# A change to a kernel

A Trainium2 kernel in raw Bass. Each change is traced through the code before it is run; then its result is given, and at the end why.

## The inputs

From the reference program:

~~~python
D_MODEL = 1024
BATCH = 1
SEQ = 256
DEPTH = 1
DEC_BATCH = 8
DEC_SEQ = 4
PAST_LEN = 2048
PAGE_SIZE = 128
A_HEADS = 8
A_HEAD_DIM = 64
A_WIDTH = A_HEADS * A_HEAD_DIM
DILATED = ((128, 1), (512, 4), (2048, 16))
WIN_MAX = max(w for w, _ in DILATED)
QB = 128
POOL_WINDOWS = (2, 4, 8, 16)
POOL_GROUPS = len(POOL_WINDOWS)
B_WIDTH = D_MODEL - A_WIDTH
POOL_GROUP_DIM = B_WIDTH // POOL_GROUPS
POOL_STATE = max(POOL_WINDOWS) - 1
MIX_IN = 3 * A_WIDTH + B_WIDTH
MIX_OUT = A_WIDTH + B_WIDTH
N_MEM = 256
X_HEADS = 4
X_HEAD_DIM = D_MODEL // X_HEADS
X_WIDTH = X_HEADS * X_HEAD_DIM
N_EXPERTS = 32
TOP_K = 4
D_FF = D_MODEL
SWIGLU_LIMIT = 7.0
SWIGLU_ALPHA = 1.702
MOE_BLOCK = 128
N_BUCKETS = 32
REL_MAX_DIST = WIN_MAX
RMS_EPS = 1e-6
NEG = -1e30
kernel_name = 'hybrid_dilated_pool_moe_decode_step'
_drawn_inputs = setup_inputs
def setup_inputs(seed: int = 0) -> dict:
    key = jax.random.key(seed)
    ks = iter(jax.random.split(key, 32))
    def nrm(shape, scale=1.0):
        return jax.random.normal(next(ks), shape, jnp.float32) * scale
    def gain(shape):
        return 1.0 + nrm(shape, 0.05)
    lb = min(WIN_MAX, PAST_LEN)
    return {
        'x_prompt': nrm((BATCH, SEQ, D_MODEL)),
        'x_sample': nrm((DEC_BATCH, DEC_SEQ, D_MODEL)),
        'cache_k_win': nrm((DEPTH, DEC_BATCH, lb, A_HEADS, A_HEAD_DIM)),
        'cache_v_win': nrm((DEPTH, DEC_BATCH, lb, A_HEADS, A_HEAD_DIM)),
        'state_pool': nrm((DEPTH, DEC_BATCH, POOL_STATE, B_WIDTH)),
        'cache_mem_k': nrm((DEPTH, DEC_BATCH, N_MEM, X_HEADS, X_HEAD_DIM)),
        'cache_mem_v': nrm((DEPTH, DEC_BATCH, N_MEM, X_HEADS, X_HEAD_DIM)),
        'mem_prompt': nrm((BATCH, N_MEM, D_MODEL)),
        'rel_bias': nrm((N_BUCKETS, A_HEADS), 0.5),
        'g_mix': gain((DEPTH, D_MODEL)),
        'w_in': nrm((DEPTH, D_MODEL, MIX_IN), D_MODEL ** -0.5),
        'w_pool': nrm((DEPTH, POOL_GROUPS, POOL_GROUP_DIM, POOL_GROUP_DIM), POOL_GROUP_DIM ** -0.5),
        'pool_scale': gain((DEPTH, B_WIDTH)),
        'w_out': nrm((DEPTH, MIX_OUT, D_MODEL), MIX_OUT ** -0.5),
        'g_mem': gain((DEPTH, D_MODEL)),
        'g_x': gain((DEPTH, D_MODEL)),
        'w_xq': nrm((DEPTH, D_MODEL, X_WIDTH), D_MODEL ** -0.5),
        'w_xk': nrm((DEPTH, D_MODEL, X_WIDTH), D_MODEL ** -0.5),
        'w_xv': nrm((DEPTH, D_MODEL, X_WIDTH), D_MODEL ** -0.5),
        'w_xo': nrm((DEPTH, X_WIDTH, D_MODEL), X_WIDTH ** -0.5),
        'g_ff': gain((DEPTH, D_MODEL)),
        'w_router': nrm((DEPTH, D_MODEL, N_EXPERTS), D_MODEL ** -0.5),
        'b_router': nrm((DEPTH, N_EXPERTS), 0.01),
        'w_gate_up': nrm((DEPTH, N_EXPERTS, D_MODEL, 2 * D_FF), D_MODEL ** -0.5),
        'b_gate_up': nrm((DEPTH, N_EXPERTS, 2 * D_FF), 0.01),
        'w_down': nrm((DEPTH, N_EXPERTS, D_FF, D_MODEL), D_FF ** -0.5),
        'b_down': nrm((DEPTH, N_EXPERTS, D_MODEL), 0.01),
        'g_final': gain((D_MODEL,)),
    }
def setup_inputs(seed=0):
    import zlib
    import numpy as np
    out = dict(_drawn_inputs(seed))
    spreads = {}
    factors = {'g_x': 3.142, 'b_gate_up': 8.0, 'b_down': 8.0}
    for name, (base, spread) in spreads.items():
        noise = np.random.default_rng([zlib.crc32(name.encode()), seed]).standard_normal(out[name].shape)
        drawn = base * np.exp(spread * noise) if base else spread * noise
        out[name] = __import__('jax').numpy.asarray(drawn.astype(out[name].dtype))
    for name, factor in factors.items():
        out[name] = (out[name] * factor).astype(out[name].dtype)
    return out
~~~

## The kernel

This version passes the check below. Parts that the changes do not touch are left out, as marked.

~~~python
import math
from contextlib import ExitStack
import concourse.bass as bass
import numpy as np
from concourse import mybir
P = 128
D = 1024
KC = D // P
SEQ, DEC_B, DEC_T = 256, 8, 4
NS = DEC_B * DEC_T
T = SEQ + NS
TOK = [(0, P), (P, P), (SEQ, NS)]
PAST = 2048
HEADS, HD = 8, 64
AW = HEADS * HD
NMEM, XH, XHD = 256, 4, 256
POOLW = (2, 4, 8, 16)
STATE = max(POOLW) - 1
# ... lines 19 to 25 left out
NEG = -1e30
EPS = 1e-6
BUCKETS = 32
TOEP = 384
# ... lines 30 to 45 left out
    toep = bias_rows(dist, np.where(ok, np.log(np.maximum(count, 1)), NEG))
    p = np.arange(P)
    far = 3 * (p // 4) + p % 4
    window = [bias_rows(512 - 4 * p, np.where(p % 4 == 0, math.log(2.0), 0.0)),
              bias_rows(2048 - 16 * far, np.where(p % 4 < 3, 0.0, NEG))]
# ... lines 51 to 53 left out
    fresh = [bias_rows(t - key_t, 0.0) for t in range(DEC_T)]
    kb, kt = np.arange(NS)[:, None] // DEC_T, np.arange(NS)[:, None] % DEC_T
    qb, qt = np.arange(NS)[None, :] // DEC_T, np.arange(NS)[None, :] % DEC_T
# ... lines 57 to 60 left out
    own = ((p[:, None] // 32 == p[:, None] // 8 % 4) & (p[:, None] % 8 == col[None, :] // HD)).astype(np.float32)
    diag = np.concatenate([own, (p[:, None] // 32 == np.arange(DEC_T)[None, :]).astype(np.float32)], 1)
# ... lines 63 to 78 left out
def build(nc, i, o):
    f32, bf16, u32, i32 = mybir.dt.float32, mybir.dt.bfloat16, mybir.dt.uint32, mybir.dt.int32
    ALU, ACT, AX = mybir.AluOpType, mybir.ActivationFunctionType, mybir.AxisListType
    ds = bass.ds
    ctx = ExitStack()
    with ctx:
        def sb(name, shape, dt=f32):
            return ctx.enter_context(nc.sbuf_tensor(name, shape, dt))
        def sem(name):
            return ctx.enter_context(nc.semaphore(name))
        toep_dram = nc.dram_tensor("toep_dram", (P, HEADS, TOEP), f32, kind="Internal").ap()
        wide = sb("wide", [P, KC, 2 * D])
        slim = sb("slim", [P, KC, D])
        x = sb("x", [P, 3, D])
        hn = sb("hn", [P, 3, D])
# ... lines 94 to 99 left out
        ident = sb("ident", [P, P])
# ... lines 101 to 103 left out
        gff = sb("gff", [P, KC])
        small = sb("small", [P, 440])
        eps = sb("eps", [P, 1])
        meansq = sb("meansq", [P, 41])
# ... lines 108 to 116 stand in the diff
        vn = att[:, 3072:4608].rearrange("p (t n) -> p t n", n=AW)
        qkvn = att[:, 0:4608].rearrange("p (c t n) -> p c t n", c=3, n=AW)
        qT = att[:, 4608:5760].rearrange("p (c n) -> p c n", n=T)
        kT = att[:, 5760:6912].rearrange("p (c n) -> p c n", n=T)
        UP = STATE + SEQ
        uP = att[:, 6912:6912 + 4 * UP].rearrange("p (g n) -> p g n", n=UP)
        bias = att[:, 8000:10048].rearrange("p (h n) -> p h n", n=SEQ)
        mvf = mv[:, :, :].rearrange("p t n -> p (t n)")
        dT = mvf[:, 0:1152].rearrange("p (g n) -> p g n", n=T)
# ... lines 126 to 128 left out
        mkTf = mkT[:, :, :].rearrange("p k n -> p (k n)")
        cb = mkTf[0:33, 0:TOEP + 10 * P]
        rb = mkTf[0:33, 1300:1308]
        wr = mkTf[:, 0:256].rearrange("p (k n) -> p k n", n=EXPERTS)
        before = mkTf[:, 256:384]
        rbrep = att[0:33, 4608:5632].rearrange("p (h n) -> p h n", n=P)
        state = scr[0:DEC_B * STATE, 1024:1536]
        wpool = scr[:, 1536:2048].rearrange("p (g n) -> p g n", n=P)
# ... lines 137 to 142 left out
        S_ = [small[:, 128 * s:128 * s + 96].rearrange("p (k t h) -> p k t h", k=3, t=DEC_T) for s in range(2)]
        bs = att[:, 10048:10048 + 64]
        bsw = sb("bsw", [P, 3, DEC_T, HEADS])
        bfr = sb("bfr", [NS, DEC_B, DEC_T, HEADS])
# ... lines 147 to 151 left out
        mx = small[:, 256:288]
        gm = small[:, 288:320]
        zs = small[:, 320:352]
        zz = small[:, 352:384]
# ... lines 156 to 164 stand in the diff
        xown = hn[:, 0:2, :].rearrange("p t n -> p (t n)")[:, 0:D + 16]
        px = att[:, 4096:4352]
        pxT = att[:, 4608:5120].rearrange("p (m b n) -> p m b n", m=2, n=32)
        xkept = [wf[:, 12288 + 1024 * s:13312 + 1024 * s] for s in range(2)]
# ... lines 169 to 202 left out
        TURN = 7
# ... lines 204 to 206 left out
        def add(*name):
            jobs.append(name)
        for t in range(3):
            for h in range(2):
                add("tr1", t, h)
        for c in range(4):
# ... lines 213 to 229 stand in the diff
        add("s", 0, 0), add("s", 0, 1)
        FILL = {(b, lot): [] for b in range(DEC_B) for lot in range(2)}
        for t in range(2):
            for h in range(2):
                FILL[0, t].append(("trm", t, h))
        for n, (t, h) in enumerate([(0, 0), (0, 1), (1, 0), (1, 1)]):
# ... lines 236 to 258 stand in the diff
                add("trck", b, m, 0), add("trck", b, m, 1)
        for t in range(3):
            add("tr2", t, 0), add("tr2", t, 1)
        for c in range(8):
# ... lines 263 to 287 left out
        bank_full = [sem(f"bank_full{b}") for b in range(TURN)]
        bank_free = [sem(f"bank_free{b}") for b in range(TURN)]
        def place(name):
            n = number[name]
            return n % TURN, n // TURN
        def take(pe, *name):
            b, use = place(name)
            if use:
                pe.wait_ge(bank_free[b], use)
            return bank[b], bank_full[b]
        def product(eng, *name):
            b, use = place(name)
            eng.wait_ge(bank_full[b], use + 1)
            return bank[b], bank_free[b]
        def read_out(eng, *name):
            b, use = place(name)
            eng.wait_ge(bank_free[b], use + 1)
        loaded = {}
        def load(eng, name, out, in_):
            eng.dma_start(out, in_).then_inc(loaded[name], 16)
        for n in ("x0", "x1", "x2", "rel", "cbias", "cfresh", "cfirst", "ident", "before", "iota", "gcol", "wr",
                  "state", "wpool", "pscale", "toep", "mem", "expert", "diag", "xdiag", "braw0", "braw1", "braw2", "brow", "bdn",
                  "gfin"):
            loaded[n] = sem(f"loaded_{n}")
# ... lines 312 to 315 left out
        w_read = sem("w_read")
        slim_used = sem("slim_used")
        out_used = sem("out_used")
        k_in = [sem("k_in0"), sem("k_in1")]
        v_in = sem("v_in")
        late_k, late_v = sem("late_k"), sem("late_v")
        ck_in = [sem(f"ck_in{s}") for s in range(4)]
# ... lines 323 to 328 stand in the diff
        pooled = sem("pooled")
        summed = sem("summed")
        expd = sem("expd")
        scaled = sem("scaled")
        scored = sem("scored")
# ... lines 334 to 346 left out
        qrows_in = sem("qrows_in")
        qparts_in = sem("qparts_in")
# ... lines 349 to 353 left out
        stored = {n: sem(f"stored_{n}") for n in ("copies", "kv", "pool", "mk", "mv", "y")}
# ... lines 355 to 371 left out
        KEEP = PAST - DEC_T
# ... lines 373 to 381 left out
        SLIM = ["w_xk", "w_xv", "w_out", "w_xq", "w_xo"]
# ... lines 383 to 386 left out
        def _(sp):
            for t, (t0, n) in enumerate(TOK):
                src = i["x_prompt"][0, t0:t0 + n, :] if t < 2 else i["x_sample"].rearrange("b t d -> (b t) d")
# ... lines 390 to 402 left out
            def copy(n):
                for _ in range(n):
                    dst, src = pieces.pop(0)
                    sp.dma_start(dst, src).then_inc(stored["copies"], 16)
            def slim_round(r):
                if r and r != 3:
                    b, use = place(SLIM_LAST[r - 1])
                    sp.wait_ge(bank_full[b], use + 1)
                src = wch(SLIM[r])
                for n, k in enumerate(LEAVES if r == 3 else range(KC)):
# ... lines 413 to 441 stand in the diff
                    sp.wait_ge(scored, b)
                    window(kwin[(b + 1) % 2], i["cache_k_win"], b + 1, k_in[(b + 1) % 2])
                if b in ROUND_AT:
# ... lines 445 to 448 left out
                sp.wait_ge(bank_full[bb], use + 1)
                window(vwin, i["cache_v_win"], b, v_in)
            copy(COPIES.pop(0))
            sp.wait_ge(scored, DEC_B)
            def cache_mem(dst, name, b, s):
                sp.dma_start(dst, i[name][0, b].rearrange("(p m) h d -> p m (h d)", p=P)).then_inc(s, 16)
# ... lines 455 to 522 left out
            for c, t in enumerate(LAST):
                n = TOK[t][1]
                sp.wait_ge(fin, c + 1)
                dst = o["y_prompt"][0, TOK[t][0]:TOK[t][0] + n, :] if t < 2 else o["y_sample"].rearrange("b t d -> (b t) d")
                sp.dma_start(dst, xout[t][0:n, :]).then_inc(stored["y"], 16)
            sp.wait_ge(stored["y"], 48)
            sp.wait_ge(stored["copies"], 16 * 4 * DEC_B)
        @block.gpsimd
        def _(pool):
            step = [0]
            def link(ins):
                step[0] += 1
# ... lines 535 to 540 stand in the diff
                pool.dma_start(gff[16 * a:16 * a + 16, :], gff_rows[a], allow_slow_non_contiguous=True).then_inc(gff_in, 16)
            for h in range(HEADS):
                read_out(pool, "toep", h)
# ... lines 544 to 560 stand in the diff
                    if b == 3:
                        for t in range(2):
                            for h in range(2):
                                read_out(pool, "mk", t, h)
                        pool.dma_start(o["mem_k_prompt"][0, 0].rearrange("(p t) h d -> p t (h d)", p=P),
                                       hn[:, 0:2, :]).then_inc(stored["mk"], 16)
# ... lines 567 to 569 left out
            pool.dma_start(o["mem_v_prompt"][0, 0].rearrange("(p t) h d -> p t (h d)", p=P), mv[:, :, :]).then_inc(stored["mv"], 16)
            for s in range(3):
                pool.wait_ge(loaded[f"braw{s}"], 16)
# ... lines 573 to 581 left out
            b_, use = place(("pvxt", 1))
# ... lines 583 to 600 left out
            b_, use = place(("xo", 1, 1))
# ... lines 602 to 615 left out
        def _(act):
            A = nc.scalar.activation
            step = [0]
            def link(ins):
                step[0] += 1
                ins.then_inc(act_done, 1)
                act.wait_ge(act_done, step[0])
            def root(col, n, src, junk, wait_eps=False):
                link(A(junk, src, ACT.Square, accum_out=meansq[0:n, col:col + 1]))
                A(stat[0:n, col:col + 1], meansq[0:n, col:col + 1], ACT.Sqrt, bias=eps[0:n, :], scale=1.0 / D).then_inc(squares, 1)
            act.wait_ge(consts, 2)
            for t, (t0, n) in enumerate(TOK):
                act.wait_ge(loaded[f"x{t}"], 16)
                root(t, n, x[0:n, t, :], hn[0:n, t, :])
            def rows_out(t):
                for c in range(3):
                    ps, s = product(act, "qkv", t, c)
                    A(qkvn[:, c, t, :], ps[:, :], ACT.Copy, scale=HD ** -0.5 if c == 0 else 1.0).then_inc(s, 1)
            for c in range(4):
                ps, s = product(act, "u", c)
                A(uP[:, c, STATE:UP], ps[:, 0:SEQ], ACT.Copy)
                link(A(unew[:, c, :], ps[:, SEQ:T], ACT.Copy))
                A(uS[:, c, :, STATE:US], ps[:, SEQ:T].rearrange("p (b t) -> p b t", t=DEC_T), ACT.Copy).then_inc(s, 1)
# ... lines 639 to 671 stand in the diff
                for h in range(2):
                    A(lg[u % 2][:, h, 0:nk], lg[u % 2][:, h, 0:nk], ACT.Exp, bias=stat[:, 8 + 4 * (u % 2) + h:9 + 4 * (u % 2) + h],
                      accum_out=stat[:, 10 + 4 * (u % 2) + h:11 + 4 * (u % 2) + h]).then_inc(expd, 1)
            def unit_pt(u):
                w = 2 * P * (UNITS[u][1] + 1)
                ps, s = product(act, "pt", u)
                A(pT[u % 2].rearrange("p c n -> p (c n)")[:, 0:w], ps[:, 0:w], ACT.Copy).then_inc(s, 1)
            def unit_out(u):
# ... lines 680 to 688 stand in the diff
                if kind == "trm":
                    for c in range(4):
                        ins = A(ta[:, 4 * h + c, P * t:P * t + P], ps[:, P * c:P * c + P], ACT.Copy,
                                scale=gcol[:, 1, 4 * h + c:4 * h + c + 1])
                    ins.then_inc(s, 1)
                elif kind == "mk":
                    A(hn[:, t, 512 * h:512 * h + 512], ps[:, :], ACT.Copy).then_inc(s, 1)
                elif kind == "trmk":
                    A(mkT[:, 4 * h:4 * h + 4, P * t:P * t + P], ps[:, :].rearrange("p (c n) -> p c n", n=P), ACT.Copy).then_inc(s, 1)
                else:
                    A(mv[:, t, 512 * h:512 * h + 512], ps[:, :], ACT.Copy).then_inc(s, 1)
            def sample_exp(b):
                act.wait_ge(shifted, b + 1)
                A(pr[:, :, :, :], pp[:, :, :, :], ACT.Exp).then_inc(sexp, 1)
            def sample_out(b):
# ... lines 704 to 737 stand in the diff
            act.wait_ge(stored["pool"], 48)
            for t, (t0, n) in enumerate(TOK):
                if t == 1:
# ... lines 741 to 744 left out
            def keys_in(b):
                for m in range(2):
                    ps, s = product(act, "trck", b, m, 0)
                    A(ktm[b % 2][:, 0:4, P * m:P * m + P], ps[:, :].rearrange("p (c n) -> p c n", n=P), ACT.Copy).then_inc(s, 1)
            act.wait_ge(stored["kv"], 64)
# ... lines 750 to 753 left out
            def prompt_exp(u):
# ... lines 755 to 758 left out
                b_, _ = place(("xs", u))
# ... lines 760 to 835 left out
        def _(dve):
            V = nc.vector
            step = [0]
            def link(ins):
                step[0] += 1
                ins.then_inc(dve_done, 1)
                dve.wait_ge(dve_done, step[0])
# ... lines 843 to 851 left out
            def norm(col, n, src, dst, count):
                inverse_root(col, n, count)
                V.tensor_scalar(dst, src, stat[0:n, col:col + 1], None, ALU.mult).then_inc(normed, 1)
# ... lines 855 to 885 left out
            for g, w in enumerate(POOLW):
# ... lines 887 to 900 left out
                dve.sem_inc(pooled, 1)
            dve.wait_ge(qrows_in, 1)
# ... lines 903 to 905 left out
            for c in (1, 2):
                r = slice(NS * c, NS * c + NS)
                link(V.tensor_tensor(qrows[r, :], qrows[r, :], qparts[r, :], ALU.subtract))
# ... lines 909 to 919 stand in the diff
                if u >= 2:
                    b_, use = place(("pt", u - 2))
                    dve.wait_ge(bank_full[b_], use + 1)
                for h in range(2):
                    ps, s = product(dve, "s", u, h)
                    V.tensor_tensor(lg[u % 2][:, h, 0:nk], ps[:, 0:nk], bias[:, 2 * hp + h, SEQ - nk:SEQ], ALU.add).then_inc(s, 1)
                for h in range(2):
                    read_out(dve, "s", u, h)
                    c = 8 + 4 * (u % 2) + h
                    V.tensor_reduce(stat[:, c:c + 1], lg[u % 2][:, h, 0:nk], AX.X, ALU.max, negate=True).then_inc(summed, 1)
            def share(u, n, nk):
                c = 10 + 4 * (u % 2)
# ... lines 932 to 943 stand in the diff
                V.tensor_tensor(pp[:, 0:3, :, :].rearrange("p k t h -> p k (t h)"), s.rearrange("p k t h -> p k (t h)"),
                                gm.unsqueeze(1).broadcast_to([P, 3, 32]), ALU.subtract)
                link(V.tensor_tensor(pp[0:NS, 3, :, :].rearrange("p t h -> p (t h)"), bfr[:, b, :, :].rearrange("p t h -> p (t h)"),
                                     gm[0:NS, :], ALU.subtract))
                dve.sem_inc(shifted, 1)
            def sums(b):
                dve.wait_ge(sexp, b + 1)
                V.tensor_reduce(zs, pr[:, :, :, :].rearrange("p k t h -> p (t h) k"), AX.X, ALU.add).then_inc(zpart, 1)
            def shares(b):
                dve.wait_ge(zall, b + 1)
                link(V.reciprocal(zz, zz))
                V.tensor_tensor(pr[:, :, :, :].rearrange("p k t h -> p k (t h)"), pr[:, :, :, :].rearrange("p k t h -> p k (t h)"),
                                zz.unsqueeze(1).broadcast_to([P, 4, 32]), ALU.mult).then_inc(prob, 1)
            def keep(b):
                if b:
                    b_, use = place(("pvt", b - 1))
                    dve.wait_ge(bank_full[b_], use + 1)
                else:
# ... lines 962 to 990 stand in the diff
                dve.wait_ge(bank_full[b_], use + 1)
            link(V.memset(qm, 0.0))
            def residual(name, t, halves=(0, 1)):
                if t < 2:
                    n = P
                    for h in halves:
                        ps, s = product(dve, name, t, h)
                        dst = x[0:n, t, 512 * h:512 * h + 512]
                        V.tensor_tensor(dst, dst, ps[0:n, :], ALU.add).then_inc(s, 1)
                    return
                ps, s = product(dve, name, 2)
                for part in range(2):
                    for h in range(2):
                        dst = x[0:NS, 2, 512 * h:512 * h + 512]
# ... lines 1005 to 1025 left out
            def xmax(u):
                if u >= 2:
                    b_, use = place(("xpt", u - 2))
# ... lines 1029 to 1193 left out
        def _(pe):
# ... lines 1195 to 1234 left out
            ins.then_inc(s, 1)
            pe.wait_ge(loaded["state"], 16)
            ps, s = take(pe, "state")
            ns = DEC_B * STATE
# ... lines 1239 to 1252 stand in the diff
            for c in range(4):
                ins = TR(ps[0:STATE, P * c:P * c + P], uP[:, c, UP - STATE:UP], ident[:, :])
            ins.then_inc(s, 1)
            ps, s = take(pe, "uts")
# ... lines 1257 to 1262 stand in the diff
                    ins = M(tk[c][0][:, :], ta[:, k, P:2 * P], wide[:, k, 512 * c:512 * c + 512], start=k == 0, stop=k == KC - 1)
                    if k == KC - 1:
# ... lines 1265 to 1288 stand in the diff
                for h in range(2):
                    ps, s = take(pe, "s", u, h)
                    r = slice(64 * h, 64 * h + 64)
                    M(ps[:, 0:nk], qT[r, hp, P * qt:P * qt + P], kT[r, hp, 0:nk], start=True, stop=True).then_inc(s, 1)
# ... lines 1293 to 1295 left out
            def turned(u):
                hp, qt = UNITS[u]
                pe.wait_ge(scaled, u + 1)
                ps, s = take(pe, "pt", u)
                for h in range(2):
                    for c in range(qt + 1):
                        z = P * ((qt + 1) * h + c)
                        ins = TR(ps[:, z:z + P], lg[u % 2][:, h, P * c:P * c + P], ident[:, :])
                ins.then_inc(s, 1)
            def unit_values(u):
                hp, qt = UNITS[u]
                read_out(pe, "pt", u)
                ps, s = take(pe, "o", u)
                for h in range(2):
                    for c in range(qt + 1):
                        hd = 64 * (2 * hp + h)
                        ins = M(ps[64 * h:64 * h + 64, 0:P], vn[:, c, hd:hd + 64], pT[u % 2][:, (qt + 1) * h + c, :], start=c == 0, stop=c == qt)
                ins.then_inc(s, 1)
# ... lines 1314 to 1362 left out
            def values(b):
                pe.wait_ge(prob, b + 1)
                pe.wait_ge(v_in, 64 * (b + 1))
                pe.wait_ge(late_v, b + 1)
                ps, s = take(pe, "pv", b)
                flat = pr[:, :, :, :].rearrange("p k t h -> p k (t h)")
                for k, kind in enumerate((2, 0, 1, 3)):
                    for t in range(DEC_T):
                        g = slice(32 * t, 32 * t + 32)
                        if kind == 3:
                            ins = M(ps[g, :], flat[0:NS, 3, :], vn[0:NS, 2, :], start=False, stop=True, tile_position=(0, 32 * t))
                        else:
                            ins = M(ps[g, :], flat[:, kind, :], vwin[:, 8 if kind == 2 else 4 * kind + t, :], start=k == 0, stop=False)
                ins.then_inc(s, 1)
            def turn_values(b):
                read_out(pe, "pv", b)
                ps, s = take(pe, "pvt", b)
# ... lines 1380 to 1409 stand in the diff
            values(DEC_B - 1)
            rows_times("out", 1, tb, P, P)
            turn_values(DEC_B - 1)
# ... lines 1413 to 1685 left out
    ins = {n: nc.dram_tensor(f"in_{n}", a.shape, _mybir.dt.from_np(a.dtype), kind="ExternalInput").ap() for n, a in arrays.items()}
# ... lines 1687 to 1690 left out
~~~

## The check

Each version is built for the chip and then run in the instruction-level simulator with its race detector on. The run must end, and the outputs must be finite and agree with the reference within bounds. A version can fail by a data race, a semaphore race, a deadlock, NaN or inf, wrong values, a read of memory that it has not written, or a refusal by the build. The simulator fills memory that was never written with NaN and refuses most reads of bytes that still belong to an earlier tile. The race detector takes semaphore waits and drains, with what follows from them, as order. Queue order serves between TensorE's matmuls and transposes, except in the row-tile case below; on another engine it does not order a compute instruction's write after an earlier compute instruction's read, whatever the distance. It also counts as data races, when nothing orders them, two engines on one PSUM bank and 32-partition quadrant, reads included; two matmuls from different row tiles of one tiling mode into one bank and quadrant; and two Pool instructions in which different Q7 cores both read or both write the same 16 partitions, the cores being counted from each operand's start partition. A wait on an engine's compute instruction covers its earlier compute instructions. Most reads of SBUF or PSUM bytes last written under another tensor's name are refused, padding included.

## Change 1, to the kernel above

~~~diff
--- before.py
+++ after.py
@@ -108,9 +108,13 @@
         idx = sb("idx", [P, 3, 8], u32)
         most = sb("most", [1, 1], i32)
         wf = wide[:, :, :].rearrange("p k n -> p (k n)")
+        slimf = slim[:, :, :].rearrange("p k n -> p (k n)")
         kwin = [wf[:, 4608 * s:4608 * s + 4608].rearrange("p (s n) -> p s n", n=AW) for s in range(2)]
+        kfirst = slimf[:, 3584:8192].rearrange("p (s n) -> p s n", n=AW)
         vwin = wf[:, 9216:13824].rearrange("p (s n) -> p s n", n=AW)
         prod = wf[:, 13824:15360].rearrange("p (s n) -> p s n", n=AW)
+        prod_first = slimf[:, 512:2048].rearrange("p (s n) -> p s n", n=AW)
+        pool_rows = slimf[0:NS, 2048:3072]
         cmem = [wf[:, 2048 * s:2048 * s + 2048].rearrange("p (m n) -> p m n", n=D) for s in range(8)]
         qn = att[:, 0:1536].rearrange("p (t n) -> p t n", n=AW)
         kn = att[:, 1536:3072].rearrange("p (t n) -> p t n", n=AW)
@@ -156,9 +160,9 @@
         stat = small[:, 384:440]
         own = hn[:, 2, 0:AW + DEC_T]
         kept = wf[:, 15360:15872]
-        qrows = wf[0:96, 13824:14336]
-        qparts = wf[0:96, 15872:16128].bitcast(bf16)
-        rowsel = wf[0:96, 16128:16144].bitcast(bf16)
+        qrows = slimf[0:96, 0:512]
+        qparts = hn[0:96, 2, 516:772].bitcast(bf16)
+        rowsel = hn[0:96, 2, 772:788].bitcast(bf16)
         ktm = [att[:, 2048 * s:2048 * s + 2048].rearrange("p (k n) -> p k n", n=NMEM) for s in range(2)]
         QB = DEC_B * (NS + DEC_T)
         qm = att[:, 4608:4608 + KC * QB]
@@ -213,17 +217,17 @@
             add("u", c)
         for c in range(3):
             add("qkv", 0, c)
-        add("bias_w"), add("bias_f"), add("state")
+        add("bias_w"), add("bias_f"), add("state"), add("qkv", 2)
         for h in range(HEADS):
             add("toep", h)
-        add("qkv", 2), add("utp"), add("uts")
+        add("utp"), add("uts"), add("trq", 2), add("trk", 2), add("fresh", 0), add("fresh", 1), add("trq", 0), add("trk", 0)
+        for g in range(4):
+            add("pool", g)
         for c in range(3):
             add("qkv", 1, c)
-        for t in range(3):
-            add("trq", t), add("trk", t)
-        add("fresh", 0), add("fresh", 1)
-        for g in range(4):
-            add("pool", g)
+        for t in range(DEC_T):
+            add("qb", 0, t)
+        add("trq", 1), add("trk", 1)
         COPIES = [8, 1, 1, 1, 1, 2, 1, 2, 2, 2, 3, 2, 1, 3]
         ROUND_AT = {3: 1, 7: 2}
         UNITS = [(hp, qt) for hp in range(4) for qt in range(2)]
@@ -236,23 +240,24 @@
             FILL[1 + n // 2, n % 2].append(("mk", t, h))
             FILL[3, n // 2].append(("trmk", t, h))
             FILL[3 + n, 1].append(("mv", t, h))
-        add("qb", 0, 0), add("qb", 0, 1)
-        for b in range(DEC_B):
-            add("qb", b, 2), add("pt", b)
+        add("qb", 1, 0), add("qb", 1, 1)
+        for lot in range(2):
+            for f in FILL[0, lot]:
+                add(*f)
+        for b in range(1, DEC_B):
+            add("qb", b, 2), add("pt", b - 1)
             if b >= 2:
                 add("pvt", b - 2)
             for f in FILL[b, 0]:
                 add(*f)
-            add("qb", b, 3), add("o", b)
-            if b + 1 < DEC_B:
-                add("s", b + 1, 0), add("s", b + 1, 1)
+            add("qb", b, 3), add("o", b - 1), add("s", b, 0), add("s", b, 1)
             if b + 1 < DEC_B:
                 add("qb", b + 1, 0), add("qb", b + 1, 1)
-            if b:
-                add("pv", b - 1)
+            add("pv", b - 1)
             for f in FILL[b, 1]:
                 add(*f)
-        add("pvt", DEC_B - 2), add("out", 0, 0), add("out", 0, 1), add("pv", DEC_B - 1)
+        add("pt", DEC_B - 1)
+        add("pvt", DEC_B - 2), add("o", DEC_B - 1), add("out", 0, 0), add("out", 0, 1), add("pv", DEC_B - 1)
         add("out", 1, 0), add("out", 1, 1), add("pvt", DEC_B - 1), add("out", 2)
         for b in range(2):
             for m in range(2):
@@ -323,6 +328,7 @@
         cv_in = [sem(f"cv_in{s}") for s in range(8)]
         toep_out = sem("toep_out")
         consts = sem("consts")
+        cleared = sem("cleared")
         squares = sem("squares")
         normed = sem("normed")
         rb_rep = sem("rb_rep")
@@ -413,29 +419,30 @@
                     if r == 3:
                         sp.wait_ge(out_used, n // 2 + 1)
                     sp.dma_start(slim[:, k, :], src[k]).then_inc(slim_in[k], 16)
-            b, use = place(("tr1", 2, 1))
-            sp.wait_ge(bank_full[b], use + 1)
-            load(sp, "mem", hn[:, 0:2, :], i["mem_prompt"][0].rearrange("(p t) d -> p t d", p=P))
-            copy(COPIES.pop(0))
-            sp.wait_ge(toep_out, 32)
-            skew = bass.AP(toep_dram.tensor, P - 1, [[HEADS * TOEP - 1, P], [TOEP, HEADS], [1, SEQ]])
-            load(sp, "toep", bias, skew)
-            copy(COPIES.pop(0))
             def window(dst, cache, b, s):
                 src = cache[0, b]
                 sp.dma_start(dst[:, 0:4, :], src[PAST - 512:PAST].rearrange("(p t) h d -> p t (h d)", p=P)).then_inc(s, 16)
                 far = src.rearrange("(p t) h d -> p t (h d)", p=P)[0:96, 0:4, :].rearrange("(g r) t n -> r g t n", r=3)
                 for r in range(3):
                     sp.dma_start(dst[r:P:4, 4:8, :], far[r]).then_inc(s, 16)
-            sp.wait_ge(w_read, 3)
-            window(kwin[0], i["cache_k_win"], 0, k_in[0])
+            sp.wait_ge(cleared, 1)
+            window(kfirst, i["cache_k_win"], 0, k_in[0])
+            b, use = place(("tr1", 2, 1))
+            sp.wait_ge(bank_full[b], use + 1)
+            load(sp, "mem", hn[:, 0:2, :], i["mem_prompt"][0].rearrange("(p t) d -> p t d", p=P))
+            load(sp, "diag", own, i["c_diag"])
+            copy(COPIES.pop(0))
+            sp.wait_ge(toep_out, 32)
+            skew = bass.AP(toep_dram.tensor, P - 1, [[HEADS * TOEP - 1, P], [TOEP, HEADS], [1, SEQ]])
+            load(sp, "toep", bias, skew)
+            copy(COPIES.pop(0))
             sp.wait_ge(w_read, 5)
             window(kwin[1], i["cache_k_win"], 1, k_in[1])
             sp.wait_ge(w_read, 7)
             window(vwin, i["cache_v_win"], 0, v_in)
+            sp.wait_ge(stored["pool"], 48)
+            sp.wait_ge(scored, 1)
             slim_round(0)
-            sp.wait_ge(stored["pool"], 48)
-            load(sp, "diag", own, i["c_diag"])
             copy(COPIES.pop(0))
             for b in range(1, DEC_B):
                 if b + 1 < DEC_B:
@@ -535,6 +542,7 @@
                 ins.then_inc(pool_done, 1)
                 pool.wait_ge(pool_done, step[0])
             nc.gpsimd.memset(ones[:, :], 1.0).then_inc(consts, 1)
+            nc.gpsimd.memset(kfirst[:, 4:8, :], 0.0).then_inc(cleared, 1)
             pool.dma_start(o["pool_sample"][0, :, 0:STATE - DEC_T, :], i["state_pool"][0, :, DEC_T:STATE, :]).then_inc(stored["pool"], 16)
             gff_rows = i["g_all"][:, 3, :].rearrange("(b k) a -> a b k", k=KC)
             for a in range(KC):
@@ -544,17 +552,18 @@
             pool.dma_start(toep_dram[:, 0:5, :], toep_sb[0]).then_inc(toep_out, 16)
             pool.dma_start(toep_dram[:, 5:8, :], toep_sb[1]).then_inc(toep_out, 16)
             read_out(pool, "utp")
-            pool.dma_start(o["pool_prompt"][0, 0], hn[0:STATE, 2, 0:512]).then_inc(stored["pool"], 16)
+            pool.dma_start(o["pool_prompt"][0, 0], pool_rows[0:STATE, 0:512]).then_inc(stored["pool"], 16)
             read_out(pool, "uts")
-            pool.dma_start(o["pool_sample"][0, :, STATE - DEC_T:STATE, :], hn[0:NS, 2, 512:1024]).then_inc(stored["pool"], 16)
-            for c, (kp, ks) in ((1, ("k_win_prompt", "k_win_sample")), (2, ("v_win_prompt", "v_win_sample"))):
-                read_out(pool, "qkv", 0, c), read_out(pool, "qkv", 1, c), read_out(pool, "qkv", 2)
-                pool.dma_start(o[kp][0, 0].rearrange("(t p) h d -> p t (h d)", p=P), qkvn[:, c, 0:2, :]).then_inc(stored["kv"], 16)
-                pool.dma_start(o[ks][0, :, KEEP:PAST].rearrange("b t h d -> b t (h d)"),
-                               qkvn[0:NS, c, 2, :]).then_inc(stored["kv"], 16)
+            pool.dma_start(o["pool_sample"][0, :, STATE - DEC_T:STATE, :], pool_rows[:, 512:1024]).then_inc(stored["pool"], 16)
             for b in range(DEC_B):
                 pool.wait_ge(scored, b + 1)
                 nc.gpsimd.partition_all_reduce(gm, mx, P, bass.bass_isa.ReduceOp.max).then_inc(gmax, 1)
+                if b == 0:
+                    for c, (kp, ks) in ((1, ("k_win_prompt", "k_win_sample")), (2, ("v_win_prompt", "v_win_sample"))):
+                        read_out(pool, "qkv", 0, c), read_out(pool, "qkv", 1, c), read_out(pool, "qkv", 2)
+                        pool.dma_start(o[kp][0, 0].rearrange("(t p) h d -> p t (h d)", p=P), qkvn[:, c, 0:2, :]).then_inc(stored["kv"], 16)
+                        pool.dma_start(o[ks][0, :, KEEP:PAST].rearrange("b t h d -> b t (h d)"),
+                                       qkvn[0:NS, c, 2, :]).then_inc(stored["kv"], 16)
                 pool.wait_ge(zpart, b + 1)
                 nc.gpsimd.partition_all_reduce(zz, zs, P, bass.bass_isa.ReduceOp.add).then_inc(zall, 1)
                 if b in (3, 4):
@@ -639,33 +648,47 @@
             rows_out(0)
             ps, s = product(act, "state")
             A(uS[:, :, :, 0:STATE], ps[:, 0:480].rearrange("p (g b n) -> p g b n", g=4, n=STATE), ACT.Copy).then_inc(s, 1)
+            def late_rows(win, done):
+                for s in range(4):
+                    ins = A(win[32 * s:32 * s + 32, 8, :], win[96:128, s, :], ACT.Copy)
+                ins.then_inc(done, 1)
+            def late_keys(b):
+                act.wait_ge(k_in[b % 2], 64 * (b // 2 + 1))
+                late_rows(kwin[b % 2] if b else kfirst, late_k)
+            def late_values(b):
+                act.wait_ge(v_in, 64 * (b + 1))
+                late_rows(vwin, late_v)
+            def turned_in(t):
+                t0, n = TOK[t]
+                for name, dst in (("trq", qT), ("trk", kT)):
+                    ps, s = product(act, name, t)
+                    A(dst[:, :, t0:t0 + n], ps[:, :].rearrange("p (c n) -> p c n", n=P)[:, :, 0:n], ACT.Copy).then_inc(s, 1)
+            late_keys(0)
+            ps, s = product(act, "qkv", 2)
+            for c in range(3):
+                ins = A(qrows[NS * c:NS * c + NS, :], ps[0:NS, :], ACT.Copy, scale=HD ** -0.5)
+            ins.then_inc(qrows_in, 1)
+            for c in range(3):
+                ins = A(qkvn[0:NS, c, 2, :], ps[NS * c:NS * c + NS, :], ACT.Copy, scale=HD ** -0.5 if c == 0 else 1.0)
+            ins.then_inc(s, 1)
             for h in range(HEADS):
                 ps, s = product(act, "toep", h)
                 A(toep_sb[h // 5][:, h % 5, :], ps[:, 0:TOEP], ACT.Copy).then_inc(s, 1)
-            ps, s = product(act, "qkv", 2)
-            for c in range(3):
-                ins = A(qkvn[0:NS, c, 2, :], ps[NS * c:NS * c + NS, :], ACT.Copy, scale=HD ** -0.5 if c == 0 else 1.0)
-            ins.then_inc(s, 1)
             ps, s = product(act, "utp")
-            A(hn[0:STATE, 2, 0:512], ps[0:STATE, :], ACT.Copy).then_inc(s, 1)
+            A(pool_rows[0:STATE, 0:512], ps[0:STATE, :], ACT.Copy).then_inc(s, 1)
             ps, s = product(act, "uts")
-            A(hn[0:NS, 2, 512:1024], ps[0:NS, :], ACT.Copy).then_inc(s, 1)
-            read_out(act, "qkv", 2)
-            b_, use = place(("qkv", 1, 2))
-            act.wait_ge(bank_full[b_], use + 1)
-            for c in range(3):
-                ins = A(qrows[NS * c:NS * c + NS, :], qn[0:NS, 2, :], ACT.Copy)
-            ins.then_inc(qrows_in, 1)
-            rows_out(1)
-            for t, (t0, n) in enumerate(TOK):
-                for name, dst in (("trq", qT), ("trk", kT)):
-                    ps, s = product(act, name, t)
-                    A(dst[:, :, t0:t0 + n], ps[:, :].rearrange("p (c n) -> p c n", n=P)[:, :, 0:n], ACT.Copy).then_inc(s, 1)
+            A(pool_rows[:, 512:1024], ps[0:NS, :], ACT.Copy).then_inc(s, 1)
+            turned_in(2), turned_in(0)
             act.wait_ge(loaded["pscale"], 16)
-            act.wait_ge(toep_out, 32)
             for g in range(4):
                 ps, s = product(act, "pool", g)
                 A(tb[:, 4 + g, :], ps[:, 0:T], ACT.Copy, scale=pscale[:, g:g + 1]).then_inc(s, 1)
+            act.wait_ge(loaded["mem"], 16)
+            for t in range(2):
+                root(3 + t, P, hn[:, t, :], mkTf[:, 0:D] if t == 0 else mkTf[:, D:2 * D])
+            rows_out(1)
+            turned_in(1)
+            act.wait_ge(toep_out, 32)
             def unit_exp(u):
                 nk = P * (UNITS[u][1] + 1)
                 act.wait_ge(summed, 2 * u + 2)
@@ -680,9 +703,6 @@
                 hp, qt = UNITS[u]
                 ps, s = product(act, "o", u)
                 A(tb[:, hp, P * qt:P * qt + P], ps[:, 0:P], ACT.Copy).then_inc(s, 1)
-            act.wait_ge(loaded["mem"], 16)
-            for t in range(2):
-                root(3 + t, P, hn[:, t, :], mkTf[:, 0:D] if t == 0 else mkTf[:, D:2 * D])
             def fill(name):
                 kind, t, h = name
                 ps, s = product(act, *name)
@@ -704,34 +724,28 @@
                 ps, s = product(act, "pvt", b)
                 c0 = SEQ + DEC_T * b
                 A(tb[:, 0:4, c0:c0 + DEC_T], ps[:, 0:16].rearrange("p (c t) -> p c t", t=DEC_T), ACT.Copy).then_inc(s, 1)
-            def late_rows(win, done):
-                for s in range(4):
-                    ins = A(win[32 * s:32 * s + 32, 8, :], win[96:128, s, :], ACT.Copy)
-                ins.then_inc(done, 1)
-            def late_keys(b):
-                act.wait_ge(k_in[b % 2], 64 * (b // 2 + 1))
-                late_rows(kwin[b % 2], late_k)
-            def late_values(b):
-                act.wait_ge(v_in, 64 * (b + 1))
-                late_rows(vwin, late_v)
             unit_exp(0)
-            late_keys(0)
-            for b in range(DEC_B):
-                unit_pt(b)
+            late_keys(1)
+            for lot in range(2):
+                for f in FILL[0, lot]:
+                    fill(f)
+            for b in range(1, DEC_B):
+                unit_pt(b - 1)
                 if b >= 2:
                     sample_out(b - 2)
-                if b:
-                    sample_exp(b - 1)
-                    late_values(b - 1)
+                sample_exp(b - 1)
+                late_values(b - 1)
                 for f in FILL[b, 0]:
                     fill(f)
-                unit_out(b)
+                unit_out(b - 1)
+                unit_exp(b)
                 if b + 1 < DEC_B:
-                    unit_exp(b + 1)
                     late_keys(b + 1)
                 for f in FILL[b, 1]:
                     fill(f)
+            unit_pt(DEC_B - 1)
             sample_out(DEC_B - 2)
+            unit_out(DEC_B - 1)
             late_values(DEC_B - 1)
             sample_exp(DEC_B - 1)
             act.wait_ge(stored["mk"], 16)
@@ -909,11 +923,6 @@
                 link(V.tensor_copy(qparts[r, :], qrows[r, :]))
             link(V.tensor_tensor(qrows[64:96, :], qrows[64:96, :], qparts[64:96, :], ALU.subtract))
             V.tensor_copy(qparts[64:96, :], qrows[64:96, :]).then_inc(qparts_in, 1)
-            for h in range(2):
-                ps, s = product(dve, "fresh", h)
-                dst = bfr[:, :, :, :].rearrange("p b t (c h) -> p h c (b t)", h=2)[:, h]
-                V.tensor_tensor(dst, dst, ps[0:NS, 0:128].rearrange("p (c q) -> p c q", q=NS), ALU.add).then_inc(s, 1)
-            dve.wait_ge(loaded["toep"], 16)
             def logits(u):
                 hp, qt = UNITS[u]
                 nk = P * (qt + 1)
@@ -932,12 +941,6 @@
                 link(V.reciprocal(stat[:, c:c + 2], stat[:, c:c + 2]))
                 V.tensor_tensor(lg[u % 2][:, :, 0:nk], lg[u % 2][:, :, 0:nk],
                                 stat[:, c:c + 2].unsqueeze(2).broadcast_to([P, 2, nk]), ALU.mult).then_inc(scaled, 1)
-            for g in range(4):
-                b_, use = place(("pool", g))
-                dve.wait_ge(bank_full[b_], use + 1)
-            logits(0)
-            for t in range(2):
-                norm(3 + t, P, hn[:, t, :], hn[:, t, :], 4 + t)
             def shift(b):
                 dve.wait_ge(gmax, b + 1)
                 s = S_[b % 2]
@@ -962,29 +965,53 @@
                     dve.wait_ge(loaded["diag"], 16)
                 ps, s = product(dve, "pv", b)
                 V.tensor_tensor(kept, ps[:, :], own[:, 0:AW], ALU.mult).then_inc(s, 1)
-            for b in range(DEC_B):
-                dve.wait_ge(expd, 2 * b + 2)
-                share(b, b + 1, P * (UNITS[b][1] + 1))
-                dve.wait_ge(k_in[b % 2], 64 * (b // 2 + 1))
-                dve.wait_ge(late_k, b + 1)
-                kw = kwin[b % 2]
-                for t in range(DEC_T):
-                    ps, s = product(dve, "qb", b, t)
-                    pair = kw[:, 0:8, :].rearrange("p (k s) n -> p k s n", k=2)[:, :, t, :]
-                    V.tensor_tensor(prod[:, 0:2, :], pair, ps[:, :].unsqueeze(1).broadcast_to([P, 2, AW]), ALU.mult)
-                    V.tensor_tensor(prod[:, 2, :], kw[:, 8, :], ps[:, :], ALU.mult).then_inc(s, 1)
-                    read_out(dve, "qb", b, t)
-                    link(V.tensor_reduce(S_[b % 2][:, :, t, :], prod.rearrange("p k (h d) -> p k h d", d=HD), AX.X, ALU.add))
-                    if b and t < 3:
-                        (shift, sums, shares)[t](b - 1)
-                    if b >= 2 and t == 0:
-                        keep(b - 2)
-                    if t == 2 and b + 1 < DEC_B:
-                        logits(b + 1)
+            def row(b, t):
+                kw, pd = (kwin[b % 2], prod) if b else (kfirst, prod_first)
+                ps, s = product(dve, "qb", b, t)
+                pair = kw[:, 0:8, :].rearrange("p (k s) n -> p k s n", k=2)[:, :, t, :]
+                V.tensor_tensor(pd[:, 0:2, :], pair, ps[:, :].unsqueeze(1).broadcast_to([P, 2, AW]), ALU.mult)
+                V.tensor_tensor(pd[:, 2, :], kw[:, 8, :], ps[:, :], ALU.mult).then_inc(s, 1)
+                read_out(dve, "qb", b, t)
+                link(V.tensor_reduce(S_[b % 2][:, :, t, :], pd.rearrange("p k (h d) -> p k h d", d=HD), AX.X, ALU.add))
+            def largest_score(b):
                 s = S_[b % 2]
                 link(V.tensor_tensor(s, s, bsw[:, :, :, :], ALU.add))
                 link(V.tensor_reduce(mx, s.rearrange("p k t h -> p (t h) k"), AX.X, ALU.max))
                 V.tensor_tensor(mx[0:NS, :], mx[0:NS, :], bfr[:, b, :, :].rearrange("p t h -> p (t h)"), ALU.max).then_inc(scored, 1)
+            for h in range(2):
+                ps, s = product(dve, "fresh", h)
+                dst = bfr[:, :, :, :].rearrange("p b t (c h) -> p h c (b t)", h=2)[:, h]
+                V.tensor_tensor(dst, dst, ps[0:NS, 0:128].rearrange("p (c q) -> p c q", q=NS), ALU.add).then_inc(s, 1)
+            dve.wait_ge(k_in[0], 64)
+            dve.wait_ge(late_k, 1)
+            for t in range(DEC_T):
+                row(0, t)
+            for h in range(2):
+                read_out(dve, "fresh", h)
+            largest_score(0)
+            for t in range(2):
+                norm(3 + t, P, hn[:, t, :], hn[:, t, :], 4 + t)
+            dve.wait_ge(loaded["toep"], 16)
+            for g in range(4):
+                b_, use = place(("pool", g))
+                dve.wait_ge(bank_full[b_], use + 1)
+            logits(0)
+            for b in range(1, DEC_B):
+                dve.wait_ge(expd, 2 * b)
+                share(b - 1, b, P * (UNITS[b - 1][1] + 1))
+                dve.wait_ge(k_in[b % 2], 64 * (b // 2 + 1))
+                dve.wait_ge(late_k, b + 1)
+                for t in range(DEC_T):
+                    row(b, t)
+                    if t < 3:
+                        (shift, sums, shares)[t](b - 1)
+                    if b >= 2 and t == 0:
+                        keep(b - 2)
+                    if t == 2:
+                        logits(b)
+                largest_score(b)
+            dve.wait_ge(expd, 2 * DEC_B)
+            share(DEC_B - 1, DEC_B, P * (UNITS[DEC_B - 1][1] + 1))
             shift(DEC_B - 1), keep(DEC_B - 2), sums(DEC_B - 1), shares(DEC_B - 1)
             for u in range(2):
                 b_, use = place(("s", DEC_B - 1, u))
@@ -1239,14 +1266,14 @@
             for c in range(4):
                 ins = TR(ps[:, ns * c:ns * c + ns], state[:, P * c:P * c + P], ident[0:ns, 0:ns])
             ins.then_inc(s, 1)
-            for h in range(HEADS):
-                ps, s = take(pe, "toep", h)
-                M(ps[:, 0:TOEP], rbrep[:, h, :], cb[:, 0:TOEP], start=True, stop=True).then_inc(s, 1)
             ps, s = take(pe, "qkv", 2)
             for k in range(KC):
                 for c in range(3):
                     ins = M(ps[NS * c:NS * c + NS, :], ta[:, k, SEQ:T], wide[:, k, 512 * c:512 * c + 512], start=k == 0, stop=k == KC - 1)
             ins.then_inc(s, 1)
+            for h in range(HEADS):
+                ps, s = take(pe, "toep", h)
+                M(ps[:, 0:TOEP], rbrep[:, h, :], cb[:, 0:TOEP], start=True, stop=True).then_inc(s, 1)
             for c in range(4):
                 read_out(pe, "u", c)
             ps, s = take(pe, "utp")
@@ -1257,6 +1284,32 @@
             for c in range(4):
                 ins = TR(ps[0:NS, P * c:P * c + P], unew[:, c, :], ident[:, :])
             ins.then_inc(s, 1)
+            def turn_rows(t):
+                t0, n = TOK[t]
+                for ci, name, src in ((0, "trq", qn), (1, "trk", kn)):
+                    read_out(pe, *(("qkv", t, ci) if t < 2 else ("qkv", 2)))
+                    ps, s = take(pe, name, t)
+                    for c in range(4):
+                        ins = TR(ps[:, P * c:P * c + n], src[0:n, t, P * c:P * c + P], ident[0:n, 0:n])
+                    ins.then_inc(s, 1)
+            turn_rows(2)
+            read_out(pe, "trq", 2), read_out(pe, "trk", 2)
+            for h in range(2):
+                ps, s = take(pe, "fresh", h)
+                for c in range(4):
+                    ins = M(ps[0:NS, NS * c:NS * c + NS], kT[64 * h:64 * h + 64, c, SEQ:T], qT[64 * h:64 * h + 64, c, SEQ:T], start=True, stop=True)
+                ins.then_inc(s, 1)
+            turn_rows(0)
+            pe.wait_ge(loaded["wpool"], 16)
+            for g in range(4):
+                pe.wait_ge(pooled, g + 1)
+                ps, s = take(pe, "pool", g)
+                M(ps[:, 0:T], wpool[:, g, :], dT[:, g, :], start=True, stop=True).then_inc(s, 1)
+            def row(b, t):
+                ps, s = take(pe, "qb", b, t)
+                r = DEC_T * b + t
+                M(ps[:, :], rowsel[:, r:r + 1].broadcast_to([96, P]), qparts, start=True, stop=True).then_inc(s, 1)
+            ROWS_AT = {1: (0, 1), 3: (2,), 4: (3,)}
             tk = [take(pe, "qkv", 1, c) for c in range(3)]
             for k in range(KC):
                 for c in range(3):
@@ -1265,24 +1318,10 @@
                         ins.then_inc(tk[c][1], 1)
                 if k < KC - 1:
                     ins.then_inc(w_read, 1)
-            for t, (t0, n) in enumerate(TOK):
-                for ci, name, src in ((0, "trq", qn), (1, "trk", kn)):
-                    read_out(pe, *(("qkv", t, ci) if t < 2 else ("qkv", 2)))
-                    ps, s = take(pe, name, t)
-                    for c in range(4):
-                        ins = TR(ps[:, P * c:P * c + n], src[0:n, t, P * c:P * c + P], ident[0:n, 0:n])
-                    ins.then_inc(s, 1)
-            for h in range(2):
-                read_out(pe, "trq", 2), read_out(pe, "trk", 2)
-                ps, s = take(pe, "fresh", h)
-                for c in range(4):
-                    ins = M(ps[0:NS, NS * c:NS * c + NS], kT[64 * h:64 * h + 64, c, SEQ:T], qT[64 * h:64 * h + 64, c, SEQ:T], start=True, stop=True)
-                ins.then_inc(s, 1)
-            pe.wait_ge(loaded["wpool"], 16)
-            for g in range(4):
-                pe.wait_ge(pooled, g + 1)
-                ps, s = take(pe, "pool", g)
-                M(ps[:, 0:T], wpool[:, g, :], dT[:, g, :], start=True, stop=True).then_inc(s, 1)
+                for t in ROWS_AT.get(k, ()):
+                    pe.wait_ge(qparts_in, 1)
+                    row(0, t)
+            turn_rows(1)
             def scores(u):
                 hp, qt = UNITS[u]
                 nk = P * (qt + 1)
@@ -1380,30 +1419,28 @@
                 for c in range(4):
                     ins = M(ps[:, 4 * c:4 * c + 4], kept[:, P * c:P * c + P], own[:, AW:AW + DEC_T], start=True, stop=True)
                 ins.then_inc(s, 1)
-            def row(b, t):
-                ps, s = take(pe, "qb", b, t)
-                r = DEC_T * b + t
-                M(ps[:, :], rowsel[:, r:r + 1].broadcast_to([96, P]), qparts, start=True, stop=True).then_inc(s, 1)
-            pe.wait_ge(qparts_in, 1)
-            row(0, 0), row(0, 1)
-            for b in range(DEC_B):
+            row(1, 0), row(1, 1)
+            for lot in range(2):
+                for f in FILL[0, lot]:
+                    fill(f)
+            for b in range(1, DEC_B):
                 row(b, 2)
-                turned(b)
+                turned(b - 1)
                 if b >= 2:
                     turn_values(b - 2)
                 for f in FILL[b, 0]:
                     fill(f)
                 row(b, 3)
-                unit_values(b)
-                if b + 1 < DEC_B:
-                    scores(b + 1)
+                unit_values(b - 1)
+                scores(b)
                 if b + 1 < DEC_B:
                     row(b + 1, 0), row(b + 1, 1)
-                if b:
-                    values(b - 1)
+                values(b - 1)
                 for f in FILL[b, 1]:
                     fill(f)
+            turned(DEC_B - 1)
             turn_values(DEC_B - 2)
+            unit_values(DEC_B - 1)
             round_[0] = 3
             read_out(pe, "o", DEC_B - 1)
             rows_times("out", 0, tb, P, 0)
~~~

### Trace

1. Inventory of the hunks.
 - Views: `kfirst` is slim columns 3584:8192, `prod_first` 512:2048, `pool_rows` 2048:3072, `qrows` 0:512. `qparts` and `rowsel` go to `hn[0:96, 2, 516:788]`.
 - Jobs: `qkv 2`, `trq/trk 2`, `fresh`, `trq/trk 0` and `pool` move earlier, and `qb 0` sits inside `qkv 1`. Units lag one batch.
 - SP: new `cleared` semaphore, first window into `kfirst`, earlier `diag`, `slim_round(0)` behind `stored["pool"]` and `scored`.
 - Pool: memset of `kfirst[:, 4:8]`, `pool_rows` as DMA sources, kv stores inside b == 0.
 - ACT: `late_keys(0)`, `qrows` from PSUM, pool copies, mem roots, and `toep_out` wait after them.
 - DVE and PE: batch 0 rows come first, loops start at b = 1.

2. Do the slim views overlap? 0:512, 512:2048, 2048:3072 and 3584:8192 are disjoint. The last is 9 × 512 = 4608 columns and ends at 8192 = KC × D. `own` takes hn columns 0:516, `qparts` 516:772 (256 words, 512 bf16), `rowsel` 772:788 (32 bf16). All are disjoint. SBUF growth is nil.

3. Is all of `kfirst` written before it is read? The near DMA fills slots 0:4. The far DMAs fill slots 4:8 at partitions r, r+4, … for r = 0..2. Partitions 3 mod 4 come from `memset(kfirst[:, 4:8, :], 0.0).then_inc(cleared, 1)`, and SP waits `cleared` 1 before its DMAs. Slot 8 comes from `late_rows`, after `k_in[0]` reaches 64. DVE waits both `k_in[0]` 64 and `late_k` 1, so no NaN remains there.

4. `k_in` counts: batch 0 gives `k_in[0]` 64. Batch 1 gives `k_in[1]` 64. Batch 2 uses `k_in[0]` again, issued after `scored` 1, and its wait is 128. The batch 0 waits precede `scored` 1, so no foreign increment can meet them. `kwin[0]` is first written after SP has passed `w_read` 7, which covers its columns 0:4608. `kwin[1]` ends at 9216, inside k = 4, and `w_read` 5 covers it.

5. `qrows`: ACT copies `ps[0:NS, :]` to partitions 0, 32, 64 with the scale, the same values as `qn` had. `qrows_in` rides on the last copy. DVE waits it, then writes `qparts` over hn row 2. Have the `tr1` reads ended? ACT took `qkv 2` through its bank semaphore, and TensorE finishes matmuls in order, as the Trainium skill's TensorE page states, so they have. The writer of `rowsel` is in omitted lines; its old place was the u columns of wide k = 7, which could be overwritten only after the u matmuls, themselves after `tr1`.

6. `diag` now waits only `tr1 2 1`. The old users of hn row 2 between, the `utp` and `uts` copies, have moved to `pool_rows`, so that load meets nobody printed.

7. When is slim overwritten? SP waits `stored["pool"]` 48: 16 for the DRAM copy, 16 each for the two rows stores. Then `scored` 1, which follows every linked reduce of `prod_first`, every read of `kfirst`, and the qparts conversion. `read_out(pool, "utp")` and `"uts"` order the stores after the copies.

8. Bank ring. PE order after state: qkv 2, toep 0..7, utp, uts, trq 2, trk 2, fresh 0, 1, trq 0, trk 0, pool 0..3, qkv 1 (three), qb 0 0..3, trq 1, trk 1. The job list is identical. `qkv 1 0` reuses `fresh 1`'s bank, seven back. DVE frees it before its first `row`, without needing qb. `qb 0 0..3` reuse the `pool` banks, freed by ACT before `rows_out(1)`. `trq 1` reuses `qkv 1 0`, complete by then. No cycle.

9. Interleaved `row(0, t)` in the open accumulation of `qkv 1`: ROWS_AT gives two after k = 1, one after 3, one after 4. Each goes to its own bank, so `start=True` clears only that one and the partial sums stand.

10. Loop at b = 1: PE row 2, turned(0) needing `scaled` 1, fills, row 3, unit_values(0), scores(1), rows of batch 2, values(0). DVE: `expd` 2, share(0), rows with shift(0), sums(0), shares(0), logits(1), row 3. ACT: unit_pt(0), sample_exp(0), late_values(0), unit_out(0), unit_exp(1), late_keys(2). late_keys(2) needs only SP's `scored` 1. shares(0) precedes logits(1), so `prob` is reachable. Middle, b = 4: late_keys(4) ran in trip 3 with `k_in[0]` 192, and keep(2) precedes ACT's sample_out(2) result. Last, b = 7: `expd` 14, no late_keys(8). After it share(7) waits `expd` 16; turned(7), turn_values(6), unit_values(7), out 0, values(7) match the jobs. Summed is 2 per unit, 16 in all.

11. SP rounds: round 1 at b = 3 waits the previous slim user from trip 2, round 2 at b = 7 one from trip 6. Neither needs a window SP has yet to issue.

12. `bfr` on one queue: the added writes are followed by rows, and `read_out(dve, "fresh", h)` precedes `largest_score(0)`. The Trainium skill's VectorE page says the pipeline drain does not secure a read after write, and this wait supplies it. `mx` for batch 1 is written after shift(0) took `gmax` 1.

13. Wide k = 7: `prod` starts at 13824 and is first written in row(1, 0), after `qb 1 0` is full, hence after `qkv 1`. Clean.

14. Mem roots now precede `rows_out(1)`; their junk fills mkTf 0:2048, over `cb`. The last `cb` reads are the toep matmuls, and ACT has consumed all eight products. `norm(3, …, 4)` and `norm(4, …, 5)` follow squares 4 and 5; ACT needs no DVE result after `scored` for them.

15. `act.wait_ge(toep_out, 32)` stood before the writes of `tb[:, 4 + g, :]` and now follows them. Do the DMA reads of `toep_sb` share those bytes? `toep_sb` holds 1920 and 1152 columns, and its definition is left out. The second could lie in tb: in slots 0:4, where later `unit_out` writes are still ordered, or in slots 4:8, where a DMA read would be unordered with ACT's write. The printed lines decide neither. mkTf is unlikely, since `cb` is live there during those copies.

16. kv stores: they wait `read_out` of `qkv 1` and `qkv 2`; ACT reaches `stored["kv"]` 64 much later. The added stores sit between gmax 1 and zpart 1, and rows_out(1) does not depend on zall.

17. Weighing: every printed new buffer, count and order closes. The riskiest new access is `kfirst`, closed by `sp.wait_ge(cleared, 1)` with `late_k`. The one open point is the moved `toep_out` wait, which could only show as a data race against hidden placement. The forecast is a pass, with that reservation.

Verdict before the run: it passes the check (chance of passing: 66 in 100).

### Result

The version passed the check. It also gave the right result on a Trainium2 chip.

## Why change 1 passed

A near version read memory that it had not written, or went out of bounds:

~~~text
RuntimeError: Attempt to read data for sbuf tensor slim (id: 7) accessed memory that's partially uninitialized
~~~

From that version to this one:

~~~diff
--- before.py
+++ after.py
@@ -329,4 +329,5 @@
         toep_out = sem("toep_out")
         consts = sem("consts")
+        cleared = sem("cleared")
         squares = sem("squares")
         normed = sem("normed")
@@ -425,4 +426,5 @@
                 for r in range(3):
                     sp.dma_start(dst[r:P:4, 4:8, :], far[r]).then_inc(s, 16)
+            sp.wait_ge(cleared, 1)
             window(kfirst, i["cache_k_win"], 0, k_in[0])
             b, use = place(("tr1", 2, 1))
@@ -541,4 +543,5 @@
                 pool.wait_ge(pool_done, step[0])
             nc.gpsimd.memset(ones[:, :], 1.0).then_inc(consts, 1)
+            nc.gpsimd.memset(kfirst[:, 4:8, :], 0.0).then_inc(cleared, 1)
             pool.dma_start(o["pool_sample"][0, :, 0:STATE - DEC_T, :], i["state_pool"][0, :, DEC_T:STATE, :]).then_inc(stored["pool"], 16)
             gff_rows = i["g_all"][:, 3, :].rearrange("(b k) a -> a b k", k=KC)
~~~

The easiest break is slots 4 to 7 of `kfirst`. The far DMAs write `dst[r:P:4, 4:8, :]` for r = 0, 1, 2, so partitions 3 mod 4 get nothing there, yet `row(0, t)` multiplies `kw[:, 0:8, :]` on all 128 partitions. In the old kernel `kwin[0]` lay over `wide`, where, likely, `w_in` had left finite numbers for the NEG of `np.where(p % 4 < 3, 0.0, NEG)` to mask. `kfirst` lies in `slim`, which nothing printed has filled at those places, because `slim_round(0)` comes only after `scored` 1.

`nc.gpsimd.memset(kfirst[:, 4:8, :], 0.0).then_inc(cleared, 1)` writes them. `sp.wait_ge(cleared, 1)` places the DMAs after it, so zeros cannot land on loaded keys and the two writers do not race. VectorE inherits that order through `k_in[0]`.

The near version lacks exactly the memset, its semaphore and the wait. Its message names `slim` as "partially uninitialized". The message does not name the instruction; likely it is the first `tensor_tensor` on `pair`. The rule, from the check and the message, is that every byte a VectorE `tensor_tensor` reads must have been written, even where a mask later hides the value. The memset without the wait was not run.

The trace in hindsight. The forecast was right. Step 3 decided it: it separates the far DMA's three partitions in four from "Partitions 3 mod 4", and gives the memset, the `cleared` wait, `k_in[0]` 64 and `late_k` 1. The closing step names the same access. Recounted and holding: view bounds in step 2, `w_read` 5 and 7, `k_in[0]` 128 and 192, the seven-bank reuse, `expd` 14 and 16.

One label in step 13 is wrong: column 13824 lies in wide k = 6, since k = 7 starts at 14336, so `prod` spans k = 6 and 7. Its conclusion holds, because `row(1, 0)` follows all of `qkv 1`. 

Step 15 rested on the left-out definition of `toep_sb`; the simulator's race detector reported nothing on the moved `toep_out` wait, which settles that doubt for the simulator. Steps 5 (the writer of `rowsel`) and 11 (`SLIM_LAST`) also leaned on lines left out.

To carry over. When a buffer moves from memory that earlier data had filled to memory not yet written, list the partitions its strided DMAs skip. Check that a full-width read of them has an earlier write, ordered before those DMAs.
